# A change to a kernel

A Trainium2 kernel in raw Bass. Each change is traced through the code before it is run; then its result is given, and at the end why.

## The inputs

From the reference program:

~~~python
D_MODEL = 1024
BATCH = 1
SEQ = 1024
DEPTH = 2
GRID_W = 64
CTX_LEN = 256
HEAD_DIM = 64
ROPE_THETA = 10000.0
NORM_EPS = 1e-6
Q_BLOCK = 128
MIX_WIDTH = D_MODEL
A_HEADS = (MIX_WIDTH // 2) // (2 * HEAD_DIM)
A_QK = A_HEADS * 2 * HEAD_DIM
A_VDIM = 2 * HEAD_DIM
A_WIDTH = A_HEADS * A_VDIM
B_HEADS = (MIX_WIDTH // 2) // HEAD_DIM
B_WIDTH = B_HEADS * HEAD_DIM
NA_ROWS = 8
NA_COLS = 16
EVEN_IN = 2 * A_QK + A_WIDTH + 3 * B_WIDTH
C_HEADS = (MIX_WIDTH // 2) // HEAD_DIM
C_KV_HEADS = 2
C_REP = C_HEADS // C_KV_HEADS
C_Q = C_HEADS * HEAD_DIM
C_KV = C_KV_HEADS * HEAD_DIM
WINDOW = 128
D_HEADDIM = 64
D_INNER = MIX_WIDTH // 2
D_HEADS = D_INNER // D_HEADDIM
D_GROUPS = 2
D_HPG = D_HEADS // D_GROUPS
D_STATE = 128
D_CONV = 5
D_XBC = D_INNER + 2 * D_GROUPS * D_STATE
SSD_CHUNK = 128
ODD_IN = C_Q + 2 * C_KV + D_XBC + D_INNER + 2 * D_HEADS
N_EXPERTS = 16
EXPERT_FF = D_MODEL
CAPACITY_FACTOR = 2
~~~

The reference program's inputs, by name, type and shape:

~~~text
x: float32 [1, 1024, 1024]
c: float32 [1, 1024]
ctx: float32 [1, 256, 1024]
c_ctx: float32 [1024]
l0_w_mod: float32 [1024, 6144]
l0_b_mod: float32 [6144]
l0_g_pre_mix: float32 [1024]
l0_g_post_mix: float32 [1024]
l0_g_pre_ffn: float32 [1024]
l0_g_post_ffn: float32 [1024]
l0_w_in: float32 [1024, 3072]
l0_w_out: float32 [1024, 1024]
l0_lam_q1: float32 [64]
l0_lam_k1: float32 [64]
l0_lam_q2: float32 [64]
l0_lam_k2: float32 [64]
l0_subln_g: float32 [128]
l0_rpb: float32 [8, 15, 31]
l0_w_router: float32 [1024, 16]
l0_w_gate: float32 [16, 1024, 1024]
l0_w_up: float32 [16, 1024, 1024]
l0_w_down: float32 [16, 1024, 1024]
l1_w_mod: float32 [1024, 6144]
l1_b_mod: float32 [6144]
l1_g_pre_mix: float32 [1024]
l1_g_post_mix: float32 [1024]
l1_g_pre_ffn: float32 [1024]
l1_g_post_ffn: float32 [1024]
l1_w_in: float32 [1024, 2320]
l1_w_out: float32 [1024, 1024]
l1_sinks: float32 [8]
l1_conv_w: float32 [5, 1, 1024]
l1_conv_b: float32 [1024]
l1_a_log_f: float32 [8]
l1_a_log_b: float32 [8]
l1_dt_bias_f: float32 [8]
l1_dt_bias_b: float32 [8]
l1_d_skip: float32 [8]
l1_gnorm_g: float32 [512]
l1_w_router: float32 [1024, 16]
l1_w_gate: float32 [16, 1024, 1024]
l1_w_up: float32 [16, 1024, 1024]
l1_w_down: float32 [16, 1024, 1024]
~~~

## The kernel

This version passes the check below. Parts that the changes do not touch are left out, as marked.

~~~python
from contextlib import ExitStack
import math
import concourse.bass as bass
from concourse import mybir
F32 = mybir.dt.float32
I32 = mybir.dt.int32
U32 = mybir.dt.uint32
ALU = mybir.AluOpType
ACT = mybir.ActivationFunctionType
AX = mybir.AxisListType
P = 128
BANK = 512
D = 1024
KD = D // P
SEQ, CTX = 1024, 256
NTX, NTC = SEQ // P, CTX // P
NT = NTX + NTC
ROWS = SEQ + CTX
# ... lines 19 to 23 left out
START = 1
SCALE = HD ** -0.5
class Signals:
    MANY = 120
    def __init__(self, nc, stack):
        self.nc, self.stack, self.ready, self.spent, self.count = nc, stack, [], [], 0
    def new(self):
        self.count += 1
        return self.stack.enter_context(self.nc.semaphore(f"signal{self.count}"))
# ... lines 33 to 38 left out
    def renew(self, sp):
        for s in self.spent:
            sp.sem_clear(s)
        while self.count < self.MANY:
            self.spent.append(self.new())
        for s in self.spent:
            sp.sem_inc(s, START)
    def ended(self, sems):
        self.ready, self.spent = self.ready + self.spent, sems
class Stage:
    signals = None
    def __init__(self, nc, name):
        self.nc, self.name, self.stack, self.sems = nc, name, ExitStack(), []
    def __enter__(self):
        return self
    def sb(self, name, shape, dt=F32):
        return self.stack.enter_context(self.nc.sbuf_tensor(f"{self.name}_{name}", shape, dt))
    def ps(self, name, shape, dt=F32):
        return self.stack.enter_context(self.nc.psum_tensor(f"{self.name}_{name}_ps", shape, dt))
    def sem(self, name):
        s = Stage.signals.take()
        self.sems.append(s)
        return s
    def renew(self, sp):
        Stage.signals.renew(sp)
    def pool_sem(self, K, name):
        return K.stack.enter_context(self.nc.semaphore(f"{self.name}_{name}"))
# ... lines 66 to 69 left out
class Ahead:
    def __init__(self, nc, K, name, side=None):
        self.nc, self.K, self.name, self.side, self.stack = nc, K, name, side, ExitStack()
    def __enter__(self):
        return self
    def sb(self, name, shape, dt=F32):
        return self.stack.enter_context(self.nc.sbuf_tensor(f"{self.name}_{name}", shape, dt, side=self.side))
    def sem(self, name):
        return Stage.signals.take()
# ... lines 79 to 81 left out
class Link:
    def __init__(self, eng, sem):
        self.eng, self.sem, self.before, self.base, self.n = eng, sem, 0, 0, 0
# ... lines 85 to 88 left out
    def turn(self, i, per):
        self.before, self.n, self.per = self.before + self.n, 0, per
        self.base = self.eng.snap(i * per + self.before)
# ... lines 92 to 94 left out
        self.base, self.n = self.before, 0
# ... lines 96 to 98 left out
def columns(ap):
    return ap.rearrange("(k p) -> p k", p=P)
WIDTH = 6 * D
CHUNKS = WIDTH // BANK
GROUPS = 4
THIRD = GROUPS * BANK
def thirds(layers):
    return [(w_mod[:, a * THIRD:(a + 1) * THIRD], b_mod[a * THIRD:(a + 1) * THIRD], mod[:, a * THIRD:(a + 1) * THIRD])
# ... lines 107 to 201 stand in the diff
        self.nc, self.rest, self.accs, self.gate = nc, rest, accs, K.gate
        self.steps = KD * len(rest)
        if places is None:
            w = st.sb(name + "_w", [P, self.SLOTS, THIRD])
            places = [w[:, s, :] for s in range(self.SLOTS)]
        self.places, self.slots = places, len(places)
        self.bias = st.sb(name + "_bias", [P, len(rest), BANK])
        self.rows = st.sb(name + "_rows", [P, len(rest), BANK])
        self.bias_in, self.multiplied, self.added, self.stored = (st.sem(f"{name}_{n}") for n in ("bias_in", "multiplied", "added", "stored"))
        self.w_in = [st.sem(f"{name}_w_in{s}") for s in range(self.slots)] if w_in is None else w_in
    def load(self, eng, n):
        a, k = divmod(n, KD)
        if n >= self.slots:
            eng.wait_ge(self.multiplied, START + n - self.slots + 1)
        eng.dma_start(self.places[n % self.slots], self.rest[a][0][k * P:(k + 1) * P, :]).then_inc(self.w_in[n % self.slots], 16)
    def load_bias(self, eng):
        for a, (_, b_mod, _) in enumerate(self.rest):
            for j in range(GROUPS):
                eng.dma_start(self.bias[strip(j), a, :], b_mod[j * BANK:(j + 1) * BANK].rearrange("(a n) -> a n", a=1).broadcast_to([2, BANK])).then_inc(self.bias_in, 16)
    def multiply(self, pe, n):
        a, k = divmod(n, KD)
        pe.wait_ge(self.w_in[n % self.slots], START + 16 * (n // self.slots + 1))
        acc = self.accs[a % len(self.accs)]
# ... lines 225 to 243 left out
class DownAhead(Ahead):
    def __init__(self, nc, K, thirds):
        super().__init__(nc, K, "down_ahead")
        self.thirds = thirds
        self.wd = self.sb("wd", [P, 2, KD, BANK])
        flat = self.wd[:].rearrange("p h k n -> p (h k n)")
        self.places = [flat[:, s * THIRD:(s + 1) * THIRD] for s in range(RestOfModulation.SLOTS)]
        self.w_in = [self.sem(f"mod_w_in{s}") for s in range(len(self.places))]
    def load(self, eng):
        for n, place in enumerate(self.places):
            eng.dma_start(place, self.thirds[0][0][n * P:(n + 1) * P, :]).then_inc(self.w_in[n], 16)
def row(vec, width):
    return vec.rearrange("(a n) -> a n", a=1).broadcast_to([P, width])
class AttentionAhead(Ahead):
    PREP = [(which, list(range(j, min(j + 4, NT)))) for which in range(2) for j in range(0, NT, 4)]
    def __init__(self, nc, K, proj, rope, subln_g, lam_vectors):
        super().__init__(nc, K, "attn_a_ahead", side="right")
        sb, sem = self.sb, self.sem
# ... lines 262 to 269 left out
        self.rows = proj.rearrange("(t p) n -> p t n", p=P)
# ... lines 271 to 279 left out
    def rotate_q(self, pool, t1, t2):
# ... lines 281 to 283 left out
        pool.sem_inc(self.rope_done, 1)
    def rotate_k(self, dve, t1, t2):
# ... lines 286 to 288 left out
        dve.sem_inc(self.rope_done, 1)
    def turn(self, pe, T, at):
# ... lines 291 to 298 left out
    def turned(self, act, T, at):
        which, tiles = self.PREP[at]
        act.wait_ge(self.t_done, START + at + 1)
        to = (self.qT, self.kT)[which][0][:, tiles[0] * P:(tiles[-1] + 1) * P]
        self.nc.scalar.activation(to, T[at % 2][:, 0:len(tiles), :].rearrange("p a b -> p (a b)"), ACT.Copy,
# ... lines 304 to 310 stand in the diff
    TURNED = (BLOCKS - 6, 6)
    xt, w, xt_in, w_sem = begun.xt, begun.w, begun.xt_in, begun.w_sem
    with Stage(nc, "proj0") as st:
# ... lines 314 to 329 stand in the diff
             "dve_step").split())
        window = WindowBias(nc, st, *window_bias)
        copied = st.pool_sem(K, "copied")
        pool_step = st.sem("pool_step")
        stored = [st.sem(f"stored{s}") for s in range(2)]
        w_rows = begun.w_rows
        t1, t2, t3, t4 = (xn[:, i, j * BANK:(j + 1) * BANK].rearrange("p (t n) -> p t n", n=HD) for i in range(2) for j in range(2))
        left, right = slice(0, COLS), slice(COLS, BANK)
        upper, lower = slice(0, HALF), slice(HALF, KD)
        def tokens(p, half):
            t = half * PAIRS + p
            return slice(t * P, (t + 1) * P)
# ... lines 342 to 347 stand in the diff
                    if i == SLOTS + 1:
                        sp.dma_start(w[:, 1], w_rows[:, :, BANK:2 * BANK]).then_inc(w_sem[1], 16)
                following.load_constants(sp)
                for i in range(2, ROUNDS):
                    sp.wait_ge(mm_done, START + (i - 1) * PAIRS * STEPS)
                    sp.dma_start(w[:, i % 2], w_rows[:, :, i * BANK:(i + 1) * BANK]).then_inc(w_sem[i % 2], 16)
                    if i == 3:
                        for s in range(2):
                            sp.wait_ge(stored[s], START + 32 * PAIRS)
# ... lines 357 to 373 left out
            def _(act):
                def evacuate(i):
                    cond = ORDER[i] // NTX
                    act.wait_ge(tp_done, START + i + 1)
                    for k in range(HALF, KD):
                        a = nc.scalar.activation(hT[:, k, ORDER[i] * P:(ORDER[i] + 1) * P], tp[i % 2][1][:, k - HALF, :], ACT.Identity,
                                                 bias=shift[:, cond, k:k + 1], scale=gain[:, cond, k:k + 1])
                    a.then_inc(ha_done, 1)
                def normed(i):
                    s = i % SLOTS
# ... lines 384 to 390 stand in the diff
                        act.wait_ge(tp_done, START + i - 1)
                    nc.scalar.activation(xn[:, i % 2], xt[:, s], ACT.Copy, scale=ms[:, i:i + 1]).then_inc(xn_done, 1)
                def keep(b):
                    act.wait_ge(mm_done, START + b * STEPS + 1)
                    after(act, dve_out, 3 * b)
                    nc.scalar.activation(kept[:, 0], X[b % 2][:, left], ACT.Copy).then_inc(act_out, 1)
                    act.wait_ge(mm_done, START + b * STEPS + 2)
                    nc.scalar.activation(kept[:, 1], Z[:, left], ACT.Copy).then_inc(act_out, 1)
                    act.wait_ge(mm_done, START + b * STEPS + 3)
                    nc.scalar.activation(kept[:, 2], X[b % 2][:, left], ACT.Copy).then_inc(act_out, 1)
                def last_quarter(b):
                    i, p = divmod(b, PAIRS)
                    act.wait_ge(mm_done, START + b * STEPS + STEPS)
                    if b >= 2:
                        act.wait_ge(stored[b % 2], START + 32 * (b // 2))
                    nc.scalar.activation(ob[:, b % 2, 1, left], X[b % 2][:, left], ACT.Copy).then_inc(act_out, 1)
                    act.wait_ge(dve_out, START + 3 * b + 3)
# ... lines 408 to 419 stand in the diff
                        evacuate(NT - 1)
                    last_quarter(b)
                for b in range(PAIRS, BLOCKS):
                    keep(b)
                    if b in range(TURNED[0], sum(TURNED)):
                        following.turned(act, T, b - TURNED[0])
# ... lines 426 to 429 left out
            def _(pe):
                def turn(i):
# ... lines 432 to 438 left out
                def step(b, n):
# ... lines 440 to 442 left out
                    if n == 0:
                        if p == 0:
                            pe.wait_ge(w_sem[s], START + 16 * (i // 2 + 1))
                        if i == 0:
                            pe.wait_ge(hv_done, START + 2 * p + 1)
                            pe.wait_ge(ha_done, START + 2 * p + 1)
                        after(pe, act_out, 4 * (b - 1))
# ... lines 450 to 462 stand in the diff
                        pe.wait_ge(act_out, START + 4 * b + 2)
                        to, by, at = Z, [rows[:, 2, k, sums] for k in range(HALF)], [w[:, s, HALF + k, right] for k in range(HALF)]
                    elif n == 4:
                        pe.wait_ge(act_out, START + 4 * b + 3)
                        to, by, at = x, [hT[:, k, c] for k in range(HALF)], [w[:, s, k, right] for k in range(HALF)]
                    elif n == 5:
# ... lines 469 to 488 stand in the diff
                    for n in range(3):
                        step(b, n)
                    if b in range(TURNED[0], sum(TURNED)):
                        following.turn(pe, T, b - TURNED[0])
                    for n in range(3, STEPS):
                        step(b, n)
            @block.vector
            def _(dve):
                link = Link(dve, dve_step)
                def column_sums(i):
                    s = i % 2
# ... lines 500 to 510 stand in the diff
                    dve.wait_ge(hv_done, START + 2 * p + 2)
                    dve.wait_ge(ha_done, START + 2 * p + 2)
                    link(nc.vector.tensor_tensor(rows[:, 0, :, to], a21, a22, ALU.add))
                    nc.vector.tensor_tensor(a21, a11, a21, ALU.subtract)
                    link(nc.vector.tensor_tensor(rows[:, 1, :, to], rows[:, 0, :, to], a11, ALU.subtract))
                    link(nc.vector.tensor_tensor(rows[:, 2, :, to], a12, rows[:, 1, :, to], ALU.subtract))
                    dve.sem_inc(rows_done, 1)
                def turned(i):
                    t, cond = ORDER[i], ORDER[i] // NTX
                    dve.wait_ge(tp_done, START + i + 1)
                    for k in range(HALF):
# ... lines 522 to 528 stand in the diff
                    dve.wait_ge(mm_done, START + b * STEPS + 4)
                    dve.wait_ge(act_out, START + 4 * b + 3)
# ... lines 531 to 549 stand in the diff
                for b in range(PAIRS, BLOCKS):
                    i, p = divmod(b, PAIRS)
                    if (i, p) == (ROUNDS - 2, 0):
                        following.rotate_k(dve, t3, t4)
                    quarters(b)
                    if p == 1 and i + 1 < ROUNDS:
                        column_sums(i + 1)
class Constants:
    def __init__(self, nc, stack):
        self.stack = stack
        self.ident = stack.enter_context(nc.sbuf_tensor("ident", [P, P], F32))
        self.neg_half = stack.enter_context(nc.sbuf_tensor("neg_half", [P, 16], F32))
        self.gate = stack.enter_context(nc.sbuf_tensor("cond_gate", [P, 2, KD], F32))
        self.eps = stack.enter_context(nc.sbuf_tensor("eps", [P, 16], F32))
        with Stage(nc, "const") as st:
            filled = st.sem("filled")
            with nc.Block() as block:
                @block.gpsimd
                def _(pool):
                    nc.gpsimd.memset(self.neg_half[:], -0.5).then_inc(filled, 1)
                    nc.gpsimd.memset(self.eps[:], EPS).then_inc(filled, 1)
                    nc.gpsimd.memset(self.ident[:], 0.0).then_inc(filled, 1)
# ... lines 572 to 584 left out
def differential_attention(nc, K, first, following, proj, layer_idx, out, rest):
# ... lines 586 to 589 left out
    AHEAD = 3
    SLOTS = 3
# ... lines 592 to 597 left out
        first, n = (0, NT) if t < NTX else (NTX, NTC)
# ... lines 599 to 607 left out
    with Stage(nc, "attn_a") as st:
# ... lines 609 to 617 left out
        ob = st.sb("ob", [P, 2, NT, P])
# ... lines 619 to 628 left out
        T = [st.ps(f"t{s}", [P, 4, P]) for s in range(2)]
# ... lines 630 to 635 left out
        exp_done = [st.sem(f"exp_done{m}") for m in range(2)]
# ... lines 637 to 639 left out
        rows = first.rows
        with nc.Block() as block:
# ... lines 642 to 696 left out
            def _(act):
                act.wait_ge(lam_sum, START + 1)
                nc.scalar.activation(ls[:], ls[:], ACT.Exp).then_inc(lam_exp, 1)
                def prep_out(h, which, tiles, at):
# ... lines 701 to 703 left out
                    nc.scalar.activation(to, T[at % 2][:, 0:len(tiles), :].rearrange("p a b -> p (a b)"), ACT.Copy,
                                         scale=SCALE if which == 0 else 1.0).then_inc(t_out, 1)
# ... lines 706 to 729 left out
                for n in range(ITEMS):
                    ahead = n + AHEAD - 1
# ... lines 732 to 750 left out
            def _(dve):
# ... lines 752 to 793 left out
                for n in range(ITEMS):
                    ahead, following = n + AHEAD, n + 1
# ... lines 796 to 884 left out
    def __init__(self, nc, st, rpb, skewed, lines):
        self.nc, self.rpb, self.skewed, self.lines = nc, rpb, skewed, lines
        self.win = st.sb("win", [GRID, 2, 15 * GRID])
        self.mask = st.sb("mask", [GRID, GRID])
        self.zeroed, self.cleared, self.spread_done, self.masked, self.step = (
            st.sem(n) for n in ("zeroed", "cleared", "spread_done", "masked", "bias_step"))
        self.win_in, self.win_out = ([st.sem(f"{n}{s}") for s in range(2)] for n in ("win_in", "win_out"))
# ... lines 892 to 905 left out
        def load(h):
            if h >= 2:
                sp.wait_ge(self.win_out[h % 2], START + 16 * (h // 2))
            sp.dma_start(self.win[:, h % 2].rearrange("w (b c) -> w b c", c=GRID), skew[:, h * 15:(h + 1) * 15, 15:15 + GRID]).then_inc(self.win_in[h % 2], 16)
# ... lines 910 to 919 left out
        link = Link(pool, self.step)
        link(nc.gpsimd.memset(mask[:], 0.0))
        link(nc.gpsimd.affine_select(out=mask[:, 0:48], in_=mask[:, 0:48], compare_op=ALU.is_ge, fill=NEG,
                                     base=8, pattern=[[1, 48]], channel_multiplier=-1))
        link(nc.gpsimd.affine_select(out=mask[:, 16:64], in_=mask[:, 16:64], compare_op=ALU.is_ge, fill=NEG,
                                     base=7 - 16, pattern=[[-1, 48]], channel_multiplier=1))
# ... lines 926 to 931 left out
    def __init__(self, nc, K, proj):
        super().__init__(nc, K, "near_ahead")
        self.q, self.k = self.sb("q", [P, NT, P]), self.sb("k", [P, NT, P])
        self.qT, self.kT = self.sb("qT", [P, ROWS]), self.sb("kT", [P, ROWS])
        self.q_in, self.k_in = self.sem("q_in"), self.sem("k_in")
        self.rows = proj.rearrange("(t p) n -> p t n", p=P)
# ... lines 938 to 941 left out
    def __init__(self, nc, K, proj):
        super().__init__(nc, K, "band_ahead", side="right")
        self.q, self.k = self.sb("q", [P, NT, P]), self.sb("k", [P, NT, P])
        self.q_in, self.k_in = self.sem("q_in"), self.sem("k_in")
        self.rows = proj.rearrange("(t p) n -> p t n", p=P)
# ... lines 947 to 954 left out
        self.turned = self.sb("turned", [P, KD // 2, queries])
# ... lines 956 to 959 left out
        self.w_in = self.sem("w_in")
# ... lines 961 to 970 left out
def local_attention(nc, K, kind, proj, lines=None, sinks=None, first=None, following=None):
    near = kind == "near"
    PAIRS = 4
    NL = 5 if near else 3
    W = NL * P + CTX
    NQ = NT if near else NTX
    ITEMS = PAIRS * NQ
    AHEAD = 3
    SLOTS = 4
# ... lines 980 to 993 left out
        first, end = span(t)
# ... lines 995 to 997 left out
        ctx = max(c, NL * P)
# ... lines 999 to 1030 left out
        bias = st.sb("bias", [P, BUFS, HEADS, CLASSES, W])
# ... lines 1032 to 1049 left out
        exp_done = [st.sem(f"exp_done{m}") for m in range(2)]
        t_out = [st.sem(f"t_out{s}") for s in range(2)]
        rows = proj.rearrange("(t p) n -> p t n", p=P)
# ... lines 1053 to 1164 left out
            def turned(eng, n, j):
                seen = rounds(tile(n))[j]
                to = aT[:, 4 * j:4 * j + len(seen), :].rearrange("p a b -> p (a b)")
                copy_turned(eng, turn_at[n] + j, to, len(seen), 1.0)
# ... lines 1169 to 1354 left out
def mix_out(nc, name, K, first, tiles, mixed, mod, g_post, g_pre, res, normed, moe, listed, down=None):
    HALF = KD // 2
    ROWS0 = first.from_rows[0] * P
    STEPS = 7
    PAIRS = tiles // 2
    SEQUENCE = [t for p in range(NTX // 2) for t in (p, p + NTX // 2)] + list(range(NTX, tiles))
    ORDER = list(first.from_turned) + list(first.from_rows)
    left, right = slice(0, BANK), slice(BANK, D)
    with Stage(nc, name) as st:
        turned, w, w_in = first.turned, dict(first.w), first.w_in
# ... lines 1365 to 1370 left out
        cols = st.sb("cols", [P, 3, HALF, BANK])
# ... lines 1372 to 1377 left out
        hT = st.sb("hT", [P, KD, P])
        sq = st.sb("sq", [P, D])
        gpost = st.sb("gpost", [P, D])
        gate = st.sb("gate", [P, 2, D])
        g = st.sb("g", [P, KD])
        shift = st.sb("shift", [P, 2, KD])
        gain = st.sb("gain", [P, 2, KD])
# ... lines 1385 to 1395 left out
        Z, W = st.ps("z", [P, BANK]), st.ps("w", [P, BANK])
# ... lines 1397 to 1417 left out
                def load(n):
                    slot, at = n % 2, tokens(n)
                    if n >= 2:
                        sp.wait_ge(to_done, START + n - 1)
                    sp.dma_start(ot[:, slot, :], mixed[at, ROWS0:ROWS0 + HALF * P]).then_inc(o_in[slot], 16)
# ... lines 1423 to 1471 left out
                def keep(p, i, bank, step):
                    act.wait_ge(mm_done, START + STEPS * p + step + 1)
                    after(act, dve_out, 3 * p)
                    nc.scalar.activation(part[:, i], bank[:], ACT.Copy).then_inc(act_out, 1)
# ... lines 1476 to 1810 left out
    HALF = SEQ // 2
    LANES = 32
    def __init__(self, nc, K, n, with_ctx):
        super().__init__(nc, K, f"listed{n}")
        self.lanes = (2 if with_ctx else 1) * self.LANES + E
        self.work = self.sb("work", [self.lanes, self.HALF])
# ... lines 1817 to 1819 left out
    HALF = Listed.HALF
    def __init__(self, nc, st, K, with_ctx, listed, bank):
        self.nc, self.K, self.with_ctx = nc, K, with_ctx
# ... lines 1823 to 1829 left out
        self.first = st.sb("first", [P, E])
# ... lines 1831 to 1833 left out
            self.strip = st.sb("strip", [P, 1])
# ... lines 1835 to 1839 left out
        self.sorted, self.turned, self.chosen, self.weighed = (st.sem(n) for n in ("sorted", "turned", "chosen", "weighed"))
# ... lines 1841 to 1843 left out
    def select(self, dve, link, between=None):
# ... lines 1845 to 1862 left out
        first, second = self.lane(0), self.lane(1)
# ... lines 1864 to 1881 left out
    def turn(self, pe):
        pe.wait_ge(self.sorted, START + 1)
        for n, source in enumerate((self.val, self.rval, self.idf, self.ridf)):
            mm = self.nc.tensor.transpose(self.bank[:, n, :], source[:], self.K.ident[0:self.lanes, 0:self.lanes])
        mm.then_inc(self.turned, 1)
class FrontAhead(Ahead):
    SLOTS = 3
    def __init__(self, nc, K, res, mod, last_mod, g_post, g_pre, w_in, conv_w, conv_b, a_logs, dt_biases):
        super().__init__(nc, K, "front_ahead", side="right")
        self.res, self.mod, self.last_mod, self.g_post, self.g_pre, self.conv_w, self.conv_b = res, mod, last_mod, g_post, g_pre, conv_w, conv_b
        self.a_logs, self.dt_biases = a_logs, dt_biases
        self.w_rows = w_in.rearrange("(k p) n -> p k n", p=P)
        self.xt = self.sb("xt", [P, self.SLOTS, D])
        self.gate, self.gpost = self.sb("gate", [P, 2, D]), self.sb("gpost", [P, D])
        self.shift, self.gain, self.g = self.sb("shift", [P, 2, KD]), self.sb("gain", [P, 2, KD]), self.sb("g", [P, KD])
# ... lines 1897 to 1901 left out
        self.xt_in = [self.sem(f"xt_in{s}") for s in range(self.SLOTS)]
        self.w_sem = [self.sem(f"w_in{s}") for s in range(2)]
# ... lines 1904 to 1925 left out
    def __init__(self, nc, K, res, mod, g_post):
        super().__init__(nc, K, "finish_ahead", side="right")
        self.res, self.mod, self.g_post = res, mod, g_post
        self.x = self.sb("x", [P, NTX, D])
        self.gate, self.gpost = self.sb("gate", [P, D]), self.sb("gpost", [P, D])
        self.vec_in, self.x_in = self.sem("vec_in"), self.sem("x_in")
    def load(self, sp):
        sp.dma_start(self.gate[:], row(self.mod[0, 5 * D:6 * D], D)).then_inc(self.vec_in, 16)
        sp.dma_start(self.gpost[:], row(self.g_post, D)).then_inc(self.vec_in, 16)
        for t in range(NTX):
            sp.dma_start(self.x[:, t, :], self.res[t * P:(t + 1) * P, :]).then_inc(self.x_in, 16)
def experts(nc, name, K, with_ctx, listed, normed, mod, g_pre, w_gate, w_up, w_down, moe, following, out=None, down=None, last_third=None):
    N = CAPX + (CAPC if with_ctx else 0)
    HALF = 4
# ... lines 1940 to 1955 left out
        shift = st.sb("shift", [P, 2, KD])
        gain = st.sb("gain", [P, 2, KD])
# ... lines 1958 to 1988 left out
        begun, pool_step = st.sem("begun"), st.sem("pool_step")
        choice = Choice(nc, st, K, with_ctx, listed, TP[0])
        g_done, s_done = st.pool_sem(K, "g_done"), st.pool_sem(K, "s_done")
        w_in = {n: [st.sem(f"{n}_in{h}") for h in range(2)] for n in ("wg", "wu", "wd")}
# ... lines 1993 to 2320 left out
        def sb(name, shape):
            return stack.enter_context(nc.sbuf_tensor(f"kept_{name}", shape, F32))
        self.hT = sb("hT", [P, KD, ROWS])
# ... lines 2324 to 2329 left out
    SLOTS = FrontAhead.SLOTS
# ... lines 2331 to 2334 left out
    hT = kept.hT
    EARLY_M, EARLY_X = 7, 5
    with Stage(nc, "front") as st:
        xt, g, shift, gain, gpost, gate, wk, w, cw = (
            first.xt, first.g, first.shift, first.gain, first.gpost, first.gate, first.wk, first.w, first.cw)
        gate_in, vec_in, wk_in, cw_in, xt_in, w_sem = first.gate_in, first.vec_in, first.wk_in, first.cw_in, first.xt_in, first.w_sem
# ... lines 2341 to 2347 left out
        ob = st.sb("ob", [P, 4, KV])
# ... lines 2349 to 2352 left out
        acc = st.sb("acc", [P, CONV_N])
# ... lines 2354 to 2375 left out
                def load(t):
                    sp.dma_start(m_of(t), moe[t * P:(t + 1) * P, :]).then_inc(m_in[t], 16)
                    if t >= SLOTS + EARLY_X:
                        sp.wait_ge(xn_done, START + t - SLOTS - EARLY_X + 1)
                        sp.wait_ge(x_out[t - SLOTS - EARLY_X], START + 16)
                    if t >= SLOTS:
                        sp.dma_start(x_of(t), res[t * P:(t + 1) * P, :]).then_inc(x_in[t], 16)
# ... lines 2383 to 2429 left out
                def evacuate(t):
                    act.wait_ge(tp_done, START + t + 1)
                    for k in range(4, KD):
                        a = nc.scalar.activation(hT[:, k, t * P:(t + 1) * P], tp[t % 2][1][:, k - 4, :], ACT.Identity,
                                                 bias=shift[:, t // NTX, k:k + 1], scale=gain[:, t // NTX, k:k + 1])
                    a.then_inc(ha_done, 1)
                def normed(t):
                    act.wait_ge(rstd_done, START + t + 1)
                    if t >= 2:
                        act.wait_ge(tp_done, START + t - 1)
                    nc.scalar.activation(xn[:, t % 2], x_of(t), ACT.Copy, scale=ms[:, t:t + 1]).then_inc(xn_done, 1)
# ... lines 2441 to 2477 left out
                def turned(c):
                    act.wait_ge(tu_done, START + c + 1)
                    for r, tiles in enumerate(ROUNDS):
                        a = nc.scalar.activation(kept.xb[:, tiles[0]:tiles[-1] + 1, c * P:(c + 1) * P], T[r][:, 0:len(tiles), :], ACT.Copy)
                    a.then_inc(ut_out, 1)
# ... lines 2483 to 2616 left out
def scan(nc, K, kept, w_in, proj, d_skip, gnorm_g, rope, out, following):
    H8 = HEADS_D
    each, half, GW = H8 // GROUPS_D, INNER // GROUPS_D, INNER // GROUPS_D
    STEPS = SCAN_STEPS
# ... lines 2621 to 2638 left out
    with Stage(nc, "scan") as st:
# ... lines 2640 to 2658 left out
        turn = following.k[:].rearrange("p t n -> p (t n)").rearrange("p (s n) -> p s n", s=4)
# ... lines 2660 to 2667 left out
        ST, OF, YD, F = (st.ps(n, [P, BANK]) for n in ("st", "of", "yd", "f"))
# ... lines 2669 to 2676 left out
        w_sem, k_in, q_out, o_out = ([st.sem(f"{n}{s}") for s in range(2)] for n in ("w_in", "k_in", "q_out", "o_out"))
        rotated, carry_set = st.sem("rotated"), st.sem("carry_set")
        w_rows = w_in.rearrange("(k p) n -> p k n", p=P)
# ... lines 2680 to 2695 left out
        with nc.Block() as block:
# ... lines 2697 to 2812 left out
            def _(dve):
# ... lines 2814 to 2855 left out
                def normed(j):
# ... lines 2857 to 2940 left out
def trunk(nc, t, out):
# ... lines 2942 to 2944 left out
    normed = dram("normed", (ROWS, D))
# ... lines 2946 to 2951 left out
    with ExitStack() as stack, nc.allow_non_contiguous_dma(reason="vectors are spread over the partitions, and weights read in column blocks"):
        Stage.signals = Signals(nc, stack)
        K = Constants(nc, stack)
        first, *rest = thirds([(t[f"l{n}_w_mod"], t[f"l{n}_b_mod"], mods[n]) for n in range(2)])
        for n in range(2):
            layer = {name[3:]: ap for name, ap in t.items() if name.startswith(f"l{n}_")}
            with_ctx = n == 0
# ... lines 2959 to 2966 stand in the diff
                with attn_ahead:
                    differential_attention(nc, K, attn_ahead, near_ahead, projs[n], n, mixed, rest[:2])
                mix_ahead = MixAhead(nc, K, n, layer["w_out"], layer["w_router"], ROWS)
# ... lines 2970 to 3019 left out
~~~

## The check

Each version is built for the chip and then run in the instruction-level simulator with its race detector on. The run must end, and the outputs must be finite and agree with the reference within bounds. A version can fail by a data race, a semaphore race, a deadlock, NaN or inf, wrong values, a read of memory that it has not written, or a refusal by the build. The simulator fills memory that was never written with NaN and refuses most reads of bytes that still belong to an earlier tile.

## Change 1, to the kernel above

~~~diff
--- before.py
+++ after.py
@@ -107,95 +107,36 @@
             for w_mod, b_mod, mod in layers for a in range(WIDTH // THIRD)]
 def strip(j):
     return slice(32 * j, 32 * j + 2)
-class ProjectAhead(Ahead):
+class FirstLoads(Ahead):
     SLOTS = 4
     HALF = NT // 2
     ORDER = [half * (NT // 2) + p for p in range(NT // 2) for half in range(2)]
-    def __init__(self, nc, K, sources, w_in, g_pre):
-        super().__init__(nc, K, "proj_ahead")
-        self.sources, self.g_pre = sources, g_pre
+    def __init__(self, nc, K, sources, c, c_ctx, third, w_in, g_pre):
+        super().__init__(nc, K, "first")
+        self.sources = sources
+        self.w_rows = w_in.rearrange("(k p) n -> p k n", p=P)
+        self.b_mod = third[1]
         self.xt = self.sb("xt", [P, self.SLOTS, D])
         self.w = self.sb("w", [P, 2, KD, BANK])
         self.g = self.sb("g", [P, KD])
-        self.shift, self.gain = self.sb("shift", [P, 2, KD]), self.sb("gain", [P, 2, KD])
-        self.w_rows = w_in.rearrange("(k p) n -> p k n", p=P)
+        self.cond = self.sb("cond", [P, 2, KD])
+        self.shared = self.sb("shared", [P, KD * THIRD])
+        self.w_mod = self.shared[:].rearrange("p (k n) -> p k n", n=THIRD)
+        self.cond_in, self.g_in = self.sem("cond_in"), self.sem("g_in")
         self.xt_in = [self.sem(f"xt_in{s}") for s in range(self.SLOTS)]
+        self.mod_in = [self.sem(f"mod_in{k}") for k in range(KD)]
         self.w_sem = [self.sem(f"w_in{s}") for s in range(2)]
-        self.g_in = self.sem("g_in")
+        sp = nc.sync
+        sp.dma_start(self.cond[:, 0, :], columns(c[0])).then_inc(self.cond_in, 16)
+        sp.dma_start(self.cond[:, 1, :], columns(c_ctx)).then_inc(self.cond_in, 16)
+        for i in range(2):
+            sp.dma_start(self.xt[:, i], self.rows(self.ORDER[i])).then_inc(self.xt_in[i], 16)
+        for k in range(KD):
+            sp.dma_start(self.w_mod[:, k, :], third[0][k * P:(k + 1) * P, :]).then_inc(self.mod_in[k], 16)
+        sp.dma_start(self.g[:], columns(g_pre)).then_inc(self.g_in, 16)
+        sp.dma_start(self.w[:, 0], self.w_rows[:, :, 0:BANK]).then_inc(self.w_sem[0], 16)
     def rows(self, t):
         return self.sources[t // NTX][(t % NTX) * P:(t % NTX + 1) * P, :]
-    def load(self, sp):
-        for i in range(2):
-            sp.dma_start(self.xt[:, i], self.rows(self.ORDER[i])).then_inc(self.xt_in[i], 16)
-        sp.dma_start(self.w[:, 0], self.w_rows[:, :, 0:BANK]).then_inc(self.w_sem[0], 16)
-        for i in range(2, self.SLOTS):
-            sp.dma_start(self.xt[:, i], self.rows(self.ORDER[i])).then_inc(self.xt_in[i], 16)
-def modulation(nc, K, c, c_ctx, third, following):
-    w_mod, b_mod, mod = third
-    with Stage(nc, "mod") as st:
-        cond = st.sb("cond", [P, 2, KD])
-        gate = K.gate
-        w = st.sb("w", [P, KD, THIRD])
-        bias = st.sb("bias", [P, BANK])
-        rows = st.sb("rows", [P, BANK])
-        acc = st.ps("acc", [P, BANK])
-        turned = st.ps("turned", [P, GROUPS, P])
-        cond_in, bias_in, exp_done, silu_done, acc_done, rows_done, turned_done, cleared, vec_done, step = (
-            st.sem(n) for n in ("cond_in", "bias_in", "exp_done", "silu_done", "acc_done", "rows_done", "turned_done", "cleared", "vec_done", "step"))
-        w_in = [st.sem(f"w_in{k}") for k in range(KD)]
-        with nc.Block() as block:
-            @block.sync
-            def _(sp):
-                sp.dma_start(cond[:, 0, :], columns(c[0])).then_inc(cond_in, 16)
-                sp.dma_start(cond[:, 1, :], columns(c_ctx)).then_inc(cond_in, 16)
-                sp.dma_start(following.g[:], columns(following.g_pre)).then_inc(following.g_in, 16)
-                for k in range(KD):
-                    sp.dma_start(w[:, k, :], w_mod[k * P:(k + 1) * P, :]).then_inc(w_in[k], 16)
-                following.load(sp)
-                st.renew(sp)
-            @block.scalar
-            def _(act):
-                act.wait_ge(cleared, START + 2)
-                for j in range(GROUPS):
-                    act.dma_start(bias[strip(j), :], b_mod[j * BANK:(j + 1) * BANK].rearrange("(a n) -> a n", a=1).broadcast_to([2, BANK])).then_inc(bias_in, 16)
-                act.wait_ge(cond_in, START + 32)
-                nc.scalar.activation(gate[:], cond[:], ACT.Exp, scale=-1.0).then_inc(exp_done, 1)
-            @block.tensor
-            def _(pe):
-                pe.wait_ge(silu_done, START + 1)
-                pe.wait_ge(cleared, START + 2)
-                for k in range(KD):
-                    pe.wait_ge(w_in[k], START + 16)
-                    for j in range(GROUPS):
-                        mm = nc.tensor.matmul(acc[strip(j), :], gate[:, :, k], w[:, k, j * BANK:(j + 1) * BANK], start=(k == 0), stop=(k == KD - 1))
-                mm.then_inc(acc_done, 1)
-                pe.wait_ge(rows_done, START + 1)
-                for b in range(GROUPS):
-                    mm = nc.tensor.transpose(turned[:, b, :], rows[:, b * P:(b + 1) * P], K.ident[:])
-                mm.then_inc(turned_done, 1)
-            @block.vector
-            def _(dve):
-                link = Link(dve, step)
-                nc.vector.memset(bias[:], 0.0).then_inc(cleared, 1)
-                nc.vector.memset(acc[:], 0.0).then_inc(cleared, 1)
-                dve.wait_ge(cleared, START + 2)
-                dve.wait_ge(exp_done, START + 1)
-                link(nc.vector.tensor_scalar(gate[:], gate[:], 1.0, None, ALU.add))
-                link(nc.vector.reciprocal(gate[:], gate[:]))
-                nc.vector.tensor_tensor(gate[:], gate[:], cond[:], ALU.mult).then_inc(silu_done, 1)
-                dve.wait_ge(bias_in, START + 16 * GROUPS)
-                dve.wait_ge(acc_done, START + 1)
-                nc.vector.tensor_tensor(rows[:], acc[:], bias[:], ALU.add).then_inc(rows_done, 1)
-                dve.wait_ge(following.g_in, START + 16)
-                dve.wait_ge(turned_done, START + 1)
-                per = GROUPS
-                for j in range(2):
-                    at = slice(j * per, (j + 1) * per)
-                    low, high = (turned[:, :, 32 * i:32 * i + 2].rearrange("p b r -> p r b") for i in (j, 2 + j))
-                    nc.vector.tensor_copy(following.shift[:, :, at], low).then_inc(vec_done, 1)
-                    nc.vector.scalar_tensor_tensor(following.gain[:, :, at], high, 1.0, following.g[:, at].unsqueeze(1).to_broadcast([P, 2, per]),
-                                                   ALU.add, ALU.mult).then_inc(vec_done, 1)
-                dve.wait_ge(vec_done, START + 4)
 class RestOfModulation:
     SLOTS = 4
     def __init__(self, nc, st, K, rest, accs, name="mod", places=None, w_in=None):
@@ -304,7 +245,7 @@
                                   scale=SCALE if which == 0 else 1.0).then_inc(self.t_out, 1)
 def project(nc, K, begun, following, res, mod, w_in, proj, window_bias):
     ROUNDS = w_in.shape[1] // BANK
-    SLOTS, ORDER, PAIRS = ProjectAhead.SLOTS, ProjectAhead.ORDER, ProjectAhead.HALF
+    SLOTS, ORDER, PAIRS = FirstLoads.SLOTS, FirstLoads.ORDER, FirstLoads.HALF
     HALF, COLS = KD // 2, BANK // 2
     BLOCKS = ROUNDS * PAIRS
     STEPS = 7
@@ -314,16 +255,20 @@
         xn = st.sb("xn", [P, 2, D])
         sq = st.sb("sq", [P, D])
         ms = st.sb("ms", [P, NT])
-        shift, gain = begun.shift, begun.gain
-        hT = st.sb("hT", [P, KD, ROWS])
+        shift, gain = st.sb("shift", [P, 2, KD]), st.sb("gain", [P, 2, KD])
+        hT = begun.shared[:, 0:KD * ROWS].rearrange("p (k n) -> p k n", n=ROWS)
         rows = st.sb("rows", [P, 3, HALF, PAIRS * P])
-        cols = st.sb("cols", [P, 2, 3, HALF, COLS])
+        cols = begun.shared[:, KD * ROWS:].rearrange("p (s i k n) -> p s i k n", s=2, i=3, k=HALF)
         kept = st.sb("kept", [P, 3, COLS])
         ob = st.sb("ob", [P, 2, 2, BANK])
+        gate, bias, cond_rows = K.gate, ob[:, 1, 0], ob[:, 1, 1]
         tp = [[st.ps(f"tp{s}{h}", [P, 4, P]) for h in range(2)] for s in range(2)]
         X = [st.ps(f"x{s}", [P, BANK]) for s in range(2)]
         Z, W = st.ps("z", [P, BANK]), st.ps("w", [P, BANK])
         T = tp[0]
+        acc, cond_turned = W, Z[:].rearrange("p (b r) -> p b r", r=P)
+        bias_in, exp_done, silu_done, acc_done, cond_rows_done, cond_turned_done, cleared, vec_done = (
+            st.sem(n) for n in ("bias_in", "exp_done", "silu_done", "acc_done", "cond_rows_done", "cond_turned_done", "cleared", "vec_done"))
         (ms_done, rstd_done, xn_done, tp_done, hv_done, ha_done, mm_done, act_out, dve_out, rows_done, cols_done,
          dve_step) = (st.sem(n) for n in (
              "ms_done rstd_done xn_done tp_done hv_done ha_done mm_done act_out dve_out rows_done cols_done "
@@ -342,6 +287,8 @@
         with nc.Block() as block:
             @block.sync
             def _(sp):
+                for i in range(2, SLOTS):
+                    sp.dma_start(xt[:, i], begun.rows(ORDER[i])).then_inc(xt_in[i], 16)
                 for i in range(SLOTS, NT):
                     sp.wait_ge(xn_done, START + i - SLOTS + 1)
                     sp.dma_start(xt[:, i % SLOTS], begun.rows(ORDER[i])).then_inc(xt_in[i % SLOTS], 16)
@@ -384,7 +331,7 @@
                     act.wait_ge(xt_in[s], START + 16 * (i // SLOTS + 1))
                     nc.scalar.activation(sq[:], xt[:, s], ACT.Square, scale=D ** -0.5, accum_out=ms[:, i:i + 1]).then_inc(ms_done, 1)
                     act.wait_ge(ms_done, START + i + 1)
-                    if i >= 1:
+                    if i >= 3:
                         evacuate(i - 1)
                     act.wait_ge(rstd_done, START + i + 1)
                     if i >= 2:
@@ -408,12 +355,24 @@
                     act.dma_start(proj[tokens(p, 0), i * BANK:(i + 1) * BANK], ob[:, b % 2, 0]).then_inc(stored[b % 2], 16)
                     act.wait_ge(act_out, START + 4 * b + 4)
                     act.dma_start(proj[tokens(p, 1), i * BANK:(i + 1) * BANK], ob[:, b % 2, 1]).then_inc(stored[b % 2], 16)
-                for i in range(3):
-                    normed(i)
+                act.wait_ge(cleared, START + 2)
+                for j in range(GROUPS):
+                    act.dma_start(bias[strip(j), :], begun.b_mod[j * BANK:(j + 1) * BANK].rearrange("(a n) -> a n", a=1).broadcast_to([2, BANK])).then_inc(bias_in, 16)
+                act.wait_ge(begun.cond_in, START + 32)
+                nc.scalar.activation(gate[:], begun.cond[:], ACT.Exp, scale=-1.0).then_inc(exp_done, 1)
+                normed(0)
+                normed(1)
+                act.wait_ge(vec_done, START + 4)
+                evacuate(0)
+                evacuate(1)
+                normed(2)
                 for b in range(PAIRS):
+                    if b == 0:
+                        keep(b)
                     if 2 * b + 3 < NT:
                         normed(2 * b + 3)
-                    keep(b)
+                    if b:
+                        keep(b)
                     if 2 * b + 4 < NT:
                         normed(2 * b + 4)
                     elif 2 * b + 4 == NT:
@@ -450,13 +409,17 @@
                         to, by, at = x, [hT[:, k, a] for k in range(HALF)], [w[:, s, k, left] for k in range(HALF)]
                     elif n == 1:
                         if p == 0:
-                            pe.wait_ge(cols_done, START + i + 1)
+                            pe.wait_ge(cols_done, START + 4 * i + 1)
                         if i == 0:
                             pe.wait_ge(rows_done, START + p + 1)
+                        if b == 0:
+                            pe.wait_ge(vec_done, START + 4)
                         if b >= 1:
                             pe.wait_ge(dve_out, START + 3 * (b - 1) + 1)
                         to, by, at = Z, [rows[:, 0, k, sums] for k in range(HALF)], [cols[:, s, 0, k, :] for k in range(HALF)]
                     elif n == 2:
+                        if p == 0:
+                            pe.wait_ge(cols_done, START + 4 * i + 3)
                         pe.wait_ge(act_out, START + 4 * b + 1)
                         to, by, at = x, [rows[:, 1, k, sums] for k in range(HALF)], [cols[:, s, 1, k, :] for k in range(HALF)]
                     elif n == 3:
@@ -469,20 +432,36 @@
                         after(pe, dve_out, 3 * b)
                         to, by, at = W, [hT[:, HALF + k, a] for k in range(HALF)], [w[:, s, HALF + k, left] for k in range(HALF)]
                     else:
+                        if p == 0:
+                            pe.wait_ge(cols_done, START + 4 * i + 4)
                         pe.wait_ge(dve_out, START + 3 * b + 2)
                         to, by, at = x, [hT[:, HALF + k, c] for k in range(HALF)], [cols[:, s, 2, k, :] for k in range(HALF)]
                     for k in range(HALF):
                         mm = nc.tensor.matmul(to[:, left], by[k], at[k], start=(k == 0 and n in (0, 1, 5)), stop=(k == HALF - 1 and n in (3, 5, 6)), skip_group_check=True)
                     mm.then_inc(mm_done, 1)
-                for i in range(3):
-                    turn(i)
+                def modulate(k):
+                    pe.wait_ge(begun.mod_in[k], START + 16)
+                    for j in range(GROUPS):
+                        mm = nc.tensor.matmul(acc[strip(j), :], gate[:, :, k], begun.w_mod[:, k, j * BANK:(j + 1) * BANK], start=(k == 0), stop=(k == KD - 1))
+                    if k == KD - 1:
+                        mm.then_inc(acc_done, 1)
+                pe.wait_ge(silu_done, START + 1)
+                pe.wait_ge(cleared, START + 2)
+                for k in range(KD):
+                    modulate(k)
+                    if k in (4, 5):
+                        turn(k - 4)
+                pe.wait_ge(cond_rows_done, START + 1)
+                for b in range(GROUPS):
+                    mm = nc.tensor.transpose(cond_turned[:, b, :], cond_rows[:, b * P:(b + 1) * P], K.ident[:])
+                mm.then_inc(cond_turned_done, 1)
                 for b in range(PAIRS):
-                    for n in range(3):
+                    for n in range(STEPS):
                         step(b, n)
-                    if 2 * b + 3 < NT:
-                        turn(2 * b + 3)
-                    for n in range(3, STEPS):
-                        step(b, n)
+                        if b == 0 and n == 1:
+                            turn(2)
+                        if n == (2 if b else 4) and 2 * b + 3 < NT:
+                            turn(2 * b + 3)
                     if 2 * b + 4 < NT:
                         turn(2 * b + 4)
                 for b in range(PAIRS, BLOCKS):
@@ -500,11 +479,12 @@
                     b11, b12, b21, b22 = (w[:, s, k, c] for k in (upper, lower) for c in (left, right))
                     dve.wait_ge(w_sem[s], START + 16 * (i // 2 + 1))
                     after(dve, mm_done, (i - 1) * PAIRS * STEPS)
-                    link(nc.vector.tensor_tensor(cols[:, s, 0], b12, b11, ALU.subtract))
-                    nc.vector.tensor_tensor(b12, b22, b12, ALU.subtract)
-                    link(nc.vector.tensor_tensor(cols[:, s, 1], b22, cols[:, s, 0], ALU.subtract))
-                    link(nc.vector.tensor_tensor(cols[:, s, 2], b21, cols[:, s, 1], ALU.subtract))
-                    dve.sem_inc(cols_done, 1)
+                    nc.vector.tensor_tensor(cols[:, s, 0], b12, b11, ALU.subtract).then_inc(cols_done, 1)
+                    dve.wait_ge(cols_done, START + 4 * i + 1)
+                    nc.vector.tensor_tensor(b12, b22, b12, ALU.subtract).then_inc(cols_done, 1)
+                    nc.vector.tensor_tensor(cols[:, s, 1], b22, cols[:, s, 0], ALU.subtract).then_inc(cols_done, 1)
+                    dve.wait_ge(cols_done, START + 4 * i + 3)
+                    nc.vector.tensor_tensor(cols[:, s, 2], b21, cols[:, s, 1], ALU.subtract).then_inc(cols_done, 1)
                 def row_sums(p):
                     a, c, to = tokens(p, 0), tokens(p, 1), slice(p * P, (p + 1) * P)
                     a11, a12, a21, a22 = hT[:, upper, a], hT[:, lower, a], hT[:, upper, c], hT[:, lower, c]
@@ -522,7 +502,7 @@
                         v = nc.vector.tensor_scalar(hT[:, k, t * P:(t + 1) * P], tp[i % 2][0][:, k, :], gain[:, cond, k:k + 1],
                                                     shift[:, cond, k:k + 1], ALU.mult, ALU.add)
                     v.then_inc(hv_done, 1)
-                def quarters(b, ahead=None):
+                def quarters(b, ahead=None, last_turned=None):
                     slot = b % 2
                     if b >= 2:
                         dve.wait_ge(stored[slot], START + 32 * (b // 2))
@@ -531,19 +511,40 @@
                     nc.vector.tensor_tensor(ob[:, slot, 0, right], Z[:, left], kept[:, 2], ALU.add).then_inc(dve_out, 1)
                     dve.wait_ge(mm_done, START + b * STEPS + 5)
                     nc.vector.tensor_tensor(ob[:, slot, 1, right], X[b % 2][:, left], kept[:, 1], ALU.add).then_inc(dve_out, 1)
+                    if last_turned is not None:
+                        turned(last_turned)
                     if ahead is not None:
                         row_sums(ahead)
                     dve.wait_ge(mm_done, START + b * STEPS + 6)
                     nc.vector.tensor_tensor(ob[:, slot, 0, left], W[:, left], kept[:, 0], ALU.add).then_inc(dve_out, 1)
+                nc.vector.memset(bias, 0.0).then_inc(cleared, 1)
+                nc.vector.memset(acc[:], 0.0).then_inc(cleared, 1)
+                dve.wait_ge(cleared, START + 2)
+                dve.wait_ge(exp_done, START + 1)
+                link(nc.vector.tensor_scalar(gate[:], gate[:], 1.0, None, ALU.add))
+                link(nc.vector.reciprocal(gate[:], gate[:]))
+                nc.vector.tensor_tensor(gate[:], gate[:], begun.cond[:], ALU.mult).then_inc(silu_done, 1)
+                dve.wait_ge(bias_in, START + 16 * GROUPS)
+                dve.wait_ge(acc_done, START + 1)
+                nc.vector.tensor_tensor(cond_rows, acc[:], bias, ALU.add).then_inc(cond_rows_done, 1)
+                dve.wait_ge(begun.g_in, START + 16)
+                dve.wait_ge(cond_turned_done, START + 1)
+                for j in range(2):
+                    at = slice(j * GROUPS, (j + 1) * GROUPS)
+                    low, high = (cond_turned[:, :, 32 * i:32 * i + 2].rearrange("p b r -> p r b") for i in (j, 2 + j))
+                    nc.vector.tensor_copy(shift[:, :, at], low).then_inc(vec_done, 1)
+                    nc.vector.scalar_tensor_tensor(gain[:, :, at], high, 1.0, begun.g[:, at].unsqueeze(1).to_broadcast([P, 2, GROUPS]),
+                                                   ALU.add, ALU.mult).then_inc(vec_done, 1)
+                dve.wait_ge(vec_done, START + 4)
                 for i in range(2):
                     turned(i)
                 row_sums(0)
                 column_sums(0)
                 turned(2)
                 for b in range(PAIRS):
-                    if 2 * b + 3 < NT:
+                    if b and 2 * b + 3 < NT:
                         turned(2 * b + 3)
-                    quarters(b, b + 1 if b + 1 < PAIRS else None)
+                    quarters(b, b + 1 if b + 1 < PAIRS else None, None if b else 3)
                     if 2 * b + 4 < NT:
                         turned(2 * b + 4)
                 column_sums(1)
@@ -2959,8 +2960,7 @@
             tiles = NT if with_ctx else NTX
             if n == 0:
                 lam = [layer[f"lam_{v}"] for v in ("q1", "k1", "q2", "k2")]
-                with ProjectAhead(nc, K, (t["x"][0], t["ctx"][0]), layer["w_in"], layer["g_pre_mix"]) as proj_ahead:
-                    modulation(nc, K, t["c"], t["c_ctx"], first, proj_ahead)
+                with FirstLoads(nc, K, (t["x"][0], t["ctx"][0]), t["c"], t["c_ctx"], first, layer["w_in"], layer["g_pre_mix"]) as proj_ahead:
                     attn_ahead = AttentionAhead(nc, K, projs[n], rope, layer["subln_g"], lam)
                     project(nc, K, proj_ahead, attn_ahead, res, mods[n], layer["w_in"], projs[n], (layer["rpb"], skewed, lines))
                 near_ahead = NearAhead(nc, K, projs[n])
~~~

### Trace

1. Hunks in order:
 - `FirstLoads` replaces `ProjectAhead` and `modulation`. It adds `cond`, `shared` `[P, KD*THIRD]`, `cond_in`, `mod_in[0..7]`, and DMAs on `nc.sync` issued in the constructor.
 - `project` names `FirstLoads`; `shift`, `gain` become stage buffers.
 - `hT` and `cols` become views of `shared`; `bias`, `cond_rows` are views of `ob` slot 1; `acc` is bank `W`, `cond_turned` is bank `Z`; eight semaphores are added.
 - SP loads `xt` slots 2 and 3 in the block.
 - ACT: the evacuation threshold in `normed` becomes `i >= 3`; a new prologue; `keep(0)` comes before `normed(3)`.
 - PE: `cols_done` is counted by fours; `modulate` is added; the turns move.
 - DVE: `column_sums` uses `cols_done`; `quarters` takes `last_turned`; the modulation arithmetic moves in.
 - `trunk` opens `FirstLoads` and no longer calls `modulation`.

2. Shapes of the views. `shared` holds 8*2048 = 16384 floats. `hT` takes 8*1280 = 10240, and `cols` takes 2*3*4*256 = 6144, together 16384. Inferred `n` in the `cols` rearrange is 256 = `COLS`. The old `hT` and `cols` had the same bytes, and `cond` adds 64 bytes, so space during `project` hardly changes. Eight PSUM banks as before: four `tp`, two `X`, `Z`, `W`.

3. Can `hT` or `cols` overwrite `w_mod` before PE has read it? All of `w_mod` is read by `modulate(0..7)`; the last matmul carries `mm.then_inc(acc_done, 1)`, and the Trainium skill's TensorE page states that matmuls complete in program order. DVE runs `dve.wait_ge(acc_done, START + 1)` before any `turned` or `column_sums`. ACT runs `act.wait_ge(vec_done, START + 4)` before `evacuate(0)`, and `vec_done` follows `acc_done` on DVE. Each incoming DMA is also covered, since PE waits `mod_in[k]` for every k. Closed on both writers.

4. The borrowed `ob` slot. DVE memsets `bias` (`ob[:, 1, 0]`) and `acc`; ACT waits `cleared` START+2 before its four bias DMAs; DVE waits `bias_in` START+64 before `cond_rows`. PE waits `cond_rows_done` before reading `ob[:, 1, 1]`. Slot 1 is next written at b = 1, by `quarters(1)` on DVE and `last_quarter(1)` on ACT, neither with a `stored` wait. Both come after `vec_done` reaches START+4, which implies `cond_turned_done`. The memset also fills the rows that the two-row strips do not, so the transposes read defined data.

5. Banks `W` and `Z`. The memset of `W` precedes PE through `pe.wait_ge(cleared, START + 2)`. The strips start at 0, 32, 64, 96, one per quadrant, each with `start` at k = 0. The PSUM page makes a zero region bank by quadrant, so the four groups do not clear each other; the interleaved `turn(0)` and `turn(1)` write `tp` banks. `W` is read by DVE for `cond_rows`; PE waits `cond_rows_done` before going on, and its next write of `W` is step 5 with `start`. `Z` is read by DVE until `vec_done` START+4; PE's first step into it has `if b == 0: pe.wait_ge(vec_done, START + 4)`. Step 0 at b = 0 lacks that wait, but it writes `X[0]`, another bank. No collision.

6. The gate chain. ACT waits `cond_in` START+32 (two DMAs, both needed), writes `gate`, increments `exp_done`; DVE waits it, links add and reciprocal, and the multiply raises `silu_done`; PE waits it. `begun.g` is guarded by `g_in` START+16. ACT reads `shift`/`gain` after `vec_done`; DVE waits on it itself before `turned(0)`.

7. Prologue of tiles. ACT: `normed(0)`, `normed(1)`, then `vec_done`, `evacuate(0)`, `evacuate(1)`, `normed(2)`. With `i >= 3`, `normed(2)` does not evacuate tile 1 twice, and `normed(3)` evacuates 2. PE needs `xn` 0 and 1 for its turns inside modulation; ACT makes both before waiting on `vec_done`, so no cycle there. `normed(2)` waits `tp_done` START+1 before rewriting `xn[:, 0]`. The body of `turn` is left out; its slot waits cannot be checked, but the call order stays 0, 1, 2, and so on.

8. Block b = 0, is there a cycle?
 - DVE: `turned(0)`, `turned(1)`, `row_sums(0)` (hv at START+2, given by `turned(0)` and `turned(1)`, and ha at START+2, given by `evacuate(0)` and `evacuate(1)`), `column_sums(0)`, `turned(2)`.
 - PE: step 0, step 1, `turn(2)` (needs `normed(2)`, which does not depend on mm_done), step 2 after `keep(0)`'s first copy.
 - ACT: `keep(0)` takes mm START+1, +2, +3. PE step 3 needs `act_out` +2, step 4 +3. Then ACT `normed(3)` evacuates tile 2, whose turn is done; PE `turn(3)` follows step 4.
 - DVE `quarters(0)`: mm +4, mm +5, then `turned(3)`, then `row_sums(1)`, which needs ha START+4, given by `evacuate(3)` in ACT's `normed(4)`; that needs only `tp_done` START+4 and not DVE's later work. PE step 5 runs freely, step 6 needs `dve_out` +2, already given. `normed(4)` finishes before `last_quarter(0)`, and `turn(4)` follows. No cycle.

9. Block b = 1: ACT `normed(5)`, then `keep(1)`; PE steps 0 to 2, then `turn(5)`; DVE `turned(4)` after `quarters(0)`, then `turned(5)`, `quarters(1, 2)`. Step 2 needs `act_out` 5, whose `dve_out` 3 is in. Block b = 4: 2b+3 = 11, no turn; 2b+4 = 12, nothing; the `NT` branch fires at b = 3. All ten tiles are turned and evacuated once.

10. `column_sums` writes `b12` in place, which PE step 4 reads. Increment 1 is cols 0, 2 is `b12`, 3 is cols 1, 4 is cols 2. DVE waits 4i+1 before overwriting `b12` (read by op 1) and 4i+3 before reading cols 1. PE waits 4i+1 for step 1, 4i+3 for step 2 and hence step 4, 4i+4 for step 6. All increments are from strict-FIFO VectorE, so a value names one instruction. Slot reuse: `after(dve, mm_done, (i - 1) * PAIRS * STEPS)` covers the last reads of round i-2. Reload of `w` waits the same count, and step 6 of that round implies op 4 was done. Closed.

11. SP's loads of `xt[2]` and `xt[3]` go to unused slots; i = 6 reuses slot 2 only after `xn_done` START+3, so `xt_in` counts stay 16, then 32.

12. The removed `st.renew(sp)` of `modulation`. Do the semaphores still start at `START`? `take` and the end of `Constants` are left out. The removed version also took its Ahead semaphores and eighteen stage ones before that renew and waited on them with `START`, so taken signals were already started there. Roughly sixteen Ahead signals, plus those of the stage, are now taken instead, under `MANY`. Whether the project block renews lies in lines left out. This stays the one open point, and nothing printed shows a fault. The constructor's DMAs sit outside a Block, on SP, in fresh memory and with later waits on every one.

13. Weighing: no fault found. The riskiest new access is `hT` over `w_mod`, closed by `dve.wait_ge(acc_done, START + 1)` and `act.wait_ge(vec_done, START + 4)`. The forecast is a pass, with the unseen signal pool as the remaining doubt.

Verdict before the run: it passes the check (chance of passing: 85 in 100).

### Result

The version passed the check. It also gave the right result on a Trainium2 chip.

## Why change 1 passed

A near version was refused by the build:

~~~text
AssertionError: ran out of SBUF while allocating tensor proj0_cols (dt.float32[128, 2, 3, 4, 256]); need 24576B, have 15744B (base=179296, top=195040)
  line 3017, in kernel: trunk(nc, args, out)
  line 2965, in trunk: project(nc, K, proj_ahead, attn_ahead, res, mods[n], layer["w_in"], projs[n], (layer["rpb"], skewed, lines))
  line 262, in project: cols = st.sb("cols", [P, 2, 3, HALF, COLS])
  line 55, in sb: return self.stack.enter_context(self.nc.sbuf_tensor(f"{self.name}_{name}", shape, dt))
~~~

From that version to this one:

~~~diff
--- before.py
+++ after.py
@@ -257,10 +257,10 @@
         ms = st.sb("ms", [P, NT])
         shift, gain = st.sb("shift", [P, 2, KD]), st.sb("gain", [P, 2, KD])
-        gate, bias, cond_rows = K.gate, st.sb("bias", [P, BANK]), st.sb("cond_rows", [P, BANK])
         hT = begun.shared[:, 0:KD * ROWS].rearrange("p (k n) -> p k n", n=ROWS)
         rows = st.sb("rows", [P, 3, HALF, PAIRS * P])
-        cols = st.sb("cols", [P, 2, 3, HALF, COLS])
+        cols = begun.shared[:, KD * ROWS:].rearrange("p (s i k n) -> p s i k n", s=2, i=3, k=HALF)
         kept = st.sb("kept", [P, 3, COLS])
         ob = st.sb("ob", [P, 2, 2, BANK])
+        gate, bias, cond_rows = K.gate, ob[:, 1, 0], ob[:, 1, 1]
         tp = [[st.ps(f"tp{s}{h}", [P, 4, P]) for h in range(2)] for s in range(2)]
         X = [st.ps(f"x{s}", [P, BANK]) for s in range(2)]
@@ -518,5 +518,5 @@
                     dve.wait_ge(mm_done, START + b * STEPS + 6)
                     nc.vector.tensor_tensor(ob[:, slot, 0, left], W[:, left], kept[:, 0], ALU.add).then_inc(dve_out, 1)
-                nc.vector.memset(bias[:], 0.0).then_inc(cleared, 1)
+                nc.vector.memset(bias, 0.0).then_inc(cleared, 1)
                 nc.vector.memset(acc[:], 0.0).then_inc(cleared, 1)
                 dve.wait_ge(cleared, START + 2)
@@ -527,5 +527,5 @@
                 dve.wait_ge(bias_in, START + 16 * GROUPS)
                 dve.wait_ge(acc_done, START + 1)
-                nc.vector.tensor_tensor(cond_rows[:], acc[:], bias[:], ALU.add).then_inc(cond_rows_done, 1)
+                nc.vector.tensor_tensor(cond_rows, acc[:], bias, ALU.add).then_inc(cond_rows_done, 1)
                 dve.wait_ge(begun.g_in, START + 16)
                 dve.wait_ge(cond_turned_done, START + 1)
~~~

The change fits because three sets of bytes are used twice.

`shared` is 16384 floats per partition. `hT` takes 10240 and `cols` the last 6144, that is 24576 bytes. `w_mod` lies in the same bytes. `dve.wait_ge(acc_done, START + 1)` orders DVE's writes after the last modulation matmul, and `act.wait_ge(vec_done, START + 4)` does so for ACT.

The near version folded only `hT`. Its `cols = st.sb("cols", [P, 2, 3, HALF, COLS])` asked for 24576 bytes with 15744 left, 8832 short, while the tail of `shared` lay unused once `w_mod` had been read. Its `bias` and `cond_rows` took another 4096, so removing those alone would still have left `cols` 4736 short.

With `cols` folded but those two kept, base 179296 plus `kept` (3072) and `ob` (8192) gives 190560. `win` and `mask` then add 7936 if `GRID` is 64, passing the 195040 top by 3456. So `ob[:, 1, 0]` and `ob[:, 1, 1]` are likely needed as well (not run). The rule on space is the message's.

Slot 1 of `ob` is written again at b = 1, after `vec_done`, which follows the transposes that read it.

The trace in hindsight. Steps 2 to 5 decided it: the views fill `shared` exactly, and each reuse of `shared`, `ob`, `W` and `Z` has its wait.

Step 8's "that needs only tp_done START+4" is true of `evacuate(3)` but would be too narrow for `normed(4)`: before `evacuate(3)` that call also waits `xt_in[0]` at START+32 and `ms_done` at START+5. Neither closes a cycle, since SP's load of tile 4 needs `xn_done` START+1 and the `ms_done` increment is ACT's own.

Step 7 left the waits in `turn` open, and step 12 the signal pool and the removed `st.renew(sp)`; both rested on left-out lines. The pass settles that neither failed in the runs made, on the simulator and on a chip.

To carry over. When stages are merged and buffers become views of one another, add up the views against the parent in bytes, and find for each reused range the wait that puts its new writer after the last old reader.
